# A change to a kernel

A Trainium2 kernel in Tile. Each change is traced through the code before it is run; then its result is given, and at the end why.

## The inputs

From the reference program:

~~~python
D_MODEL = 2048
BATCH = 1
SEQ = 512
DEPTH = 2
N_MIXERS = 2
N_NSA_LAYERS = (DEPTH + N_MIXERS - 1) // N_MIXERS
N_HGRN_LAYERS = DEPTH // N_MIXERS
RMS_EPS = 1e-6
NEG = -1e30
BIG = 1e30
NSA_HEADS = 16
NSA_KV_GROUPS = 4
NSA_HEAD_DIM = 128
NSA_REP = NSA_HEADS // NSA_KV_GROUPS
CMP_BLOCK = 32
CMP_STRIDE = 16
CMP_HIDDEN = NSA_HEAD_DIM
SEL_BLOCK = 64
SEL_TOPK = 16
WINDOW = 512
Q_BLOCK = 128
SEL_Q_CHUNK = 16
ROPE_THETA = 500000.0
ROPE_DIM = NSA_HEAD_DIM // 4
NSA_KVW = NSA_KV_GROUPS * NSA_HEAD_DIM
NSA_IN = NSA_HEADS * NSA_HEAD_DIM + 6 * NSA_KVW + 3 * NSA_HEADS + NSA_HEADS * NSA_HEAD_DIM
HGRN_HEADS = 16
HGRN_F_DIM = 128
HGRN_I_DIM = D_MODEL // HGRN_HEADS
HGRN_CHUNK = 32
HGRN_IN = 2 * HGRN_HEADS * HGRN_F_DIM + 2 * HGRN_HEADS * HGRN_I_DIM
kernel_name = "nsa_hgrn2_interleaved_hybrid"
_drawn_inputs = setup_inputs
def setup_inputs(seed: int = 0) -> dict:
    key = jax.random.key(seed)
    ks = jax.random.split(key, 20)
    f32 = jnp.float32
    D, d, l = D_MODEL, NSA_HEAD_DIM, CMP_BLOCK
    offset = jax.random.randint(ks[0], (BATCH,), 0, 4096, dtype=jnp.int32)
    positions = offset[:, None] + jnp.arange(SEQ, dtype=jnp.int32)[None, :]
    return {
        "x": jax.random.normal(ks[1], (BATCH, SEQ, D), f32),
        "positions": positions,
        "norm_w": 1.0 + 0.01 * jax.random.normal(ks[2], (DEPTH, D), f32),
        "final_norm_w": 1.0 + 0.01 * jax.random.normal(ks[3], (D,), f32),
        "nsa_w_in": jax.random.normal(ks[4], (N_NSA_LAYERS, D, NSA_IN), f32) * D ** -0.5,
        "nsa_ck_pos": 0.02 * jax.random.normal(ks[5], (N_NSA_LAYERS, l, d), f32),
        "nsa_ck_w1": jax.random.normal(ks[6], (N_NSA_LAYERS, l, d, CMP_HIDDEN), f32) * (l * d) ** -0.5,
        "nsa_ck_w2": jax.random.normal(ks[7], (N_NSA_LAYERS, CMP_HIDDEN, d), f32) * CMP_HIDDEN ** -0.5,
        "nsa_cv_pos": 0.02 * jax.random.normal(ks[8], (N_NSA_LAYERS, l, d), f32),
        "nsa_cv_w1": jax.random.normal(ks[9], (N_NSA_LAYERS, l, d, CMP_HIDDEN), f32) * (l * d) ** -0.5,
        "nsa_cv_w2": jax.random.normal(ks[10], (N_NSA_LAYERS, CMP_HIDDEN, d), f32) * CMP_HIDDEN ** -0.5,
        "nsa_w_out": jax.random.normal(ks[11], (N_NSA_LAYERS, NSA_HEADS * d, D), f32) * (NSA_HEADS * d) ** -0.5,
        "hgrn_w_in": jax.random.normal(ks[12], (N_HGRN_LAYERS, D, HGRN_IN), f32) * D ** -0.5,
        "hgrn_lb_logits": jax.random.normal(ks[13], (N_HGRN_LAYERS, HGRN_HEADS * HGRN_F_DIM), f32),
        "hgrn_gnorm_w": 1.0 + 0.01 * jax.random.normal(ks[14], (N_HGRN_LAYERS, HGRN_I_DIM), f32),
        "hgrn_w_out": jax.random.normal(ks[15], (N_HGRN_LAYERS, HGRN_HEADS * HGRN_I_DIM, D), f32) * (HGRN_HEADS * HGRN_I_DIM) ** -0.5,
    }
def setup_inputs(seed=0):
    import zlib
    import numpy as np
    out = dict(_drawn_inputs(seed))
    spreads = {}
    factors = {'norm_w': 7.409,
     'final_norm_w': 34.64,
     'nsa_ck_pos': 8.0,
     'nsa_cv_pos': 36.403,
     'hgrn_gnorm_w': 63.072}
    for name, (base, spread) in spreads.items():
        noise = np.random.default_rng([zlib.crc32(name.encode()), seed]).standard_normal(out[name].shape)
        drawn = base * np.exp(spread * noise) if base else spread * noise
        out[name] = __import__('jax').numpy.asarray(drawn.astype(out[name].dtype))
    for name, factor in factors.items():
        out[name] = (out[name] * factor).astype(out[name].dtype)
    return out
~~~

## The kernel

This version passes the check below. Parts that the changes do not touch are left out, as marked.

~~~python
import math
from contextlib import ExitStack
import numpy as np
import concourse.bass as bass
import concourse.tile as tile
# ... lines 6 to 11 stand in the diff
ALU = mybir.AluOpType
PSUM = bass.MemoryType.PSUM
S = 512
D = 2048
NT = S // 128
KT = D // 128
EPS = 1e-6
NEG = -1e30
HD = 128
GROUPS = 4
REP = 4
N_HEADS = 16
# ... lines 24 to 26 left out
NSA_Q, NSA_KC, NSA_VC, NSA_KS, NSA_VS, NSA_KW, NSA_VW, NSA_GL, NSA_Z = (
# ... lines 28 to 33 left out
def two_pi_parts(bits=12, n=3):
    out, rest = [], 2 * math.pi
    for _ in range(n):
        e = math.floor(math.log2(abs(rest))) + 1 - bits
        p = math.floor(rest / 2.0 ** e) * 2.0 ** e
        out.append(p)
        rest -= p
    return out
class Trunk:
    def __init__(self, ctx, tc, aps):
        self.tc, self.nc, self.ctx = tc, tc.nc, ctx
        self.__dict__.update(aps)
        pool = lambda name, bufs, **k: ctx.enter_context(tc.tile_pool(name=name, bufs=bufs, **k))
        self.consts = pool("consts", 1)
        self.wpool = pool("weights", 3)
        self.work = pool("work", 2)
        self.pproj = pool("pproj", 2, space=PSUM)
# ... lines 51 to 54 left out
    def copy(self, out, in_):
        self.flip ^= 1
        if self.flip:
            self.nc.scalar.copy(out, in_)
        else:
            self.nc.vector.tensor_copy(out, in_)
    def split(self, x, hi, lo):
        self.nc.scalar.copy(hi, x)
        self.nc.vector.tensor_tensor(out=lo, in0=x, in1=hi.bitcast(F32), op=ALU.subtract)
    def load_split(self, ap, shape, tags=("whi", "wlo")):
        raw = self.wpool.tile(shape, F32, name="raw", tag="raw")
        self.nc.sync.dma_start(raw, ap)
        parts, n = [], shape[1] // 2
        for i in range(2):
            hi = self.wpool.tile([128, n, shape[2]], F32R, name=tags[0], tag=tags[0], bufs=5)
            lo = self.wpool.tile([128, n, shape[2]], F32R, name=tags[1], tag=tags[1], bufs=5)
            self.split(raw[:, i * n:(i + 1) * n, :], hi, lo)
            parts += [(hi[:, k, :], lo[:, k, :]) for k in range(n)]
        return parts
    def proj(self, w, c0):
        acc = self.pproj.tile([128, S], F32, name="acc", tag="acc")
        for c in range(2):
            src = w[c * 1024:(c + 1) * 1024, c0:c0 + 128].rearrange("(k p) n -> p k n", p=128)
            for k, (hi, lo) in enumerate(self.load_split(src, [128, 8, 128])):
                kt = c * 8 + k
                first, last = kt == 0, kt == KT - 1
                self.nc.tensor.matmul(acc, hi, self.hhi[:, kt, :], start=first, stop=False)
                self.nc.tensor.matmul(acc, hi, self.hlo[:, kt, :], start=False, stop=False)
                self.nc.tensor.matmul(acc, lo, self.hhi[:, kt, :], start=False, stop=last)
        return acc
    def proj_pair(self, w, ca, cb):
        mm = self.nc.tensor.matmul
        units = []
        for c0, tags in ((ca, ("whi", "wlo")), (cb, ("ohi", "olo"))):
            parts = []
            for c in range(2):
                src = w[c * 1024:(c + 1) * 1024, c0:c0 + 128].rearrange("(k p) n -> p k n", p=128)
                parts += self.load_split(src, [128, 8, 128], tags)
            units.append((self.pproj.tile([128, S], F32, name="acc", tag="acc"), parts))
        for half in range(2):
            ts = slice(half * 256, (half + 1) * 256)
            for acc, parts in units:
                for kt, (hi, lo) in enumerate(parts):
                    mm(acc[:, ts], hi, self.hhi[:, kt, ts], start=kt == 0, stop=False)
                    mm(acc[:, ts], hi, self.hlo[:, kt, ts], start=False, stop=False)
                    mm(acc[:, ts], lo, self.hhi[:, kt, ts], start=False, stop=kt == KT - 1)
        return units[0][0], units[1][0]
    def out_proj(self, w, h0, og, tiles=range(NT), then=None):
# ... lines 103 to 105 left out
        for e in range(8):
            es = slice(e * 256, (e + 1) * 256)
            src = w[h0 * 128:(h0 + n) * 128, es].rearrange("(k p) n -> p k n", p=128)
            parts = self.load_split(src, [128, n, 256])
            for t0 in tiles[::2]:
                acc = self.pproj.tile([128, S], F32, name="acc", tag="acc").rearrange("p (t n) -> p t n", t=2)
                for t in range(2):
                    ts = slice((t0 + t) * 128, (t0 + t + 1) * 128)
                    for i, k in enumerate(order):
                        hi, lo = parts[k]
                        ohi, olo = (o[:, ts] for o in og[k])
                        nc.tensor.matmul(acc[:, t, :], ohi, hi, start=i == 0, stop=False)
                        nc.tensor.matmul(acc[:, t, :], ohi, lo, start=False, stop=False)
                        nc.tensor.matmul(acc[:, t, :], olo, hi, start=False, stop=i == n - 1)
                xs = self.x_all[:, t0:t0 + 2, es]
                nc.vector.tensor_tensor(out=xs, in0=acc, in1=xs, op=ALU.add)
                if then and e % 2:
                    then(t0, e // 2)
                    then(t0 + 1, e // 2)
    def transpose4(self, src, dst):
        p = self.ptr.tile([128, 4, 128], F32, name="pt", tag="pt")
        for j in range(4):
# ... lines 128 to 134 stand in the diff
        p = self.ptr.tile([128, 4, 128], F32, name="pt", tag="pt")
        self.nc.tensor.transpose(p[:, 0, :n], t, self.ident[:n, :n])
        self.nc.vector.tensor_copy(dst, p[:, 0, :n])
    def setup(self, ncon):
        self.ncon = ncon
        with self.tc.tile_pool(name="setuptmp", bufs=1) as tmp:
            self._setup(tmp)
            self.rope_tables()
    def _setup(self, tmp):
        nc, consts = self.nc, self.consts
        rows = tmp.tile([2 * KT, 128], F32, name="nwrows")
        nc.sync.dma_start(rows, self.norm_w.rearrange("l (k p) -> (l k) p", p=128))
        self.x_all = consts.tile([128, NT, D], F32, name="x_all")
        self.x_sb = [self.x_all[:, t, :] for t in range(NT)]
        for t in range(NT):
# ... lines 150 to 154 left out
        pj = self.pj = tmp.tile([128, 128], F32, name="pj")
        nc.gpsimd.iota(pj, pattern=[[-1, 128]], base=0, channel_multiplier=1,
                       allow_small_or_imprecise_dtypes=True)
        self.ident = consts.tile([128, 128], F32, name="ident")
        nc.vector.tensor_scalar(self.ident, pj, 0.0, None, op0=ALU.is_equal)
        self.causal = self.ncon.tile([128, S], F32, name="causal")
        nc.vector.memset(self.causal[:, :384], 0.0)
        nc.vector.tensor_scalar(self.causal[:, 384:], pj, 0.0, NEG, op0=ALU.is_lt, op1=ALU.mult)
        self.cmask = self.ncon.tile([128, NT, 32], F32, name="cmask")
        nc.gpsimd.iota(self.cmask, pattern=[[128, NT], [-CSTRIDE, 32]], base=-(CBLOCK - 1),
                       channel_multiplier=1, allow_small_or_imprecise_dtypes=True)
        nc.vector.tensor_scalar(self.cmask, self.cmask, 0.0, NEG, op0=ALU.is_lt, op1=ALU.mult)
        self.nw = consts.tile([128, 2 * KT], F32, name="nw")
        self.flip_rows(rows, 2 * KT, self.nw)
# ... lines 169 to 175 stand in the diff
    def _rope_tables(self, work):
        nc, consts = self.nc, self.consts
        R = 32
        rt = lambda name, tag="rope_b": work.tile([R, S], F32, name=name, tag=tag)
        row = work.tile([R, 16], F32, name="invrow", tag="small_a")
        for j, v in enumerate(INV_FREQ):
            nc.vector.memset(row[:, j:j + 1], v)
        pick = work.tile([R, 16], F32, name="pick", tag="small_b")
        pick2 = work.tile([R, 16], F32, name="pick2", tag="small_b")
        nc.vector.tensor_scalar(pick, self.pj[:R, :16], 0.0, None, op0=ALU.is_equal)
        nc.vector.tensor_scalar(pick2, self.pj[:R, :16], 16.0, None, op0=ALU.is_equal)
        nc.vector.tensor_tensor(out=pick, in0=pick, in1=pick2, op=ALU.add)
        nc.vector.tensor_tensor(out=pick, in0=pick, in1=row, op=ALU.mult)
        inv = work.tile([R, 1], F32, name="inv", tag="small_c")
        nc.vector.tensor_reduce(inv, pick, axis=mybir.AxisListType.X, op=ALU.add)
        sgn = work.tile([R, 1], F32, name="sgn", tag="small_d")
        nc.vector.tensor_scalar(sgn, self.pj[:R, 15:16], 0.0, None, op0=ALU.is_gt)
        nc.vector.tensor_scalar(sgn, sgn, 2.0, -1.0, op0=ALU.mult, op1=ALU.add)
# ... lines 194 to 206 stand in the diff
        nc.gpsimd.tensor_scalar(nh, n, 1.0 / 2048, magic, op0=ALU.mult, op1=ALU.add)
        nc.gpsimd.tensor_scalar(nh, nh, -magic, 2048.0, op0=ALU.add, op1=ALU.mult)
        nc.gpsimd.tensor_tensor(out=n, in0=n, in1=nh, op=ALU.subtract)
        for c in two_pi_parts():
            for part in (nh, n):
                w = rt("w")
                nc.gpsimd.tensor_scalar(w, part, -c, None, op0=ALU.mult)
                nc.gpsimd.tensor_tensor(out=r, in0=r, in1=w, op=ALU.add)
        lim = 3.1415925
        nc.gpsimd.tensor_scalar(r, r, -lim, lim, op0=ALU.max, op1=ALU.min)
        ra = rt("ra")
# ... lines 218 to 229 stand in the diff
        nc, work = self.nc, self.work
        rs = work.tile([128, 1], F32, name="rs", tag="rs")
        nc.vector.tensor_reduce(rs, self.ss[t], axis=mybir.AxisListType.X, op=ALU.add)
# ... lines 233 to 244 stand in the diff
            p = self.ptr.tile([128, 4, 128], F32, name="pt", tag="pt")
            if scale_on_pe:
                for j in range(4):
                    nc.tensor.matmul(p[:, j, :], xs[:, j * 128:(j + 1) * 128], diag, start=True, stop=True)
            else:
                xn = work.tile([128, S], F32, name="xn", tag="tmp", bufs=3)
                if c % 2:
                    nc.vector.tensor_scalar(xn, xs, rs, None, op0=ALU.mult)
                else:
                    nc.scalar.activation(xn, xs, AF.Copy, scale=rs)
                for j in range(4):
                    nc.tensor.transpose(p[:, j, :], xn[:, j * 128:(j + 1) * 128], self.ident)
            w = self.nw[:, layer * KT + c * 4:layer * KT + c * 4 + 4]
            y = work.tile([128, 4, 128], F32, name="y", tag="tmp", bufs=3)
            nc.vector.tensor_tensor(out=y, in0=p, in1=w[:, :, None].to_broadcast([128, 4, 128]), op=ALU.mult)
            self.split(y, self.hhi[:, c * 4:(c + 1) * 4, ts], self.hlo[:, c * 4:(c + 1) * 4, ts])
    def load_final_norm(self, pool, tags):
        fw = self.final_norm_w
        self.fw = []
        for c, tag in enumerate(tags):
            t = pool.tile([128, S], F32, name="fw", tag=tag)
            self.nc.sync.dma_start(t, bass.AP(tensor=fw.tensor, offset=fw.offset + c * S, ap=[[0, 128], [1, S]]))
            self.fw.append(t)
    def last_out_proj(self, w, h0, og, out):
        nc = self.nc
        n = len(og)
        src = w[h0 * 128:(h0 + n) * 128, :].rearrange("(k p) n -> p k n", p=128)
        for e in range(4):
            raw = self.wpool.tile([128, n, 512], F32, name="raw", tag="raw")
            nc.sync.dma_start(raw, src[:, :, e * 512:(e + 1) * 512])
            self.split(raw, self.hhi[:, e * n:(e + 1) * n, :], self.hlo[:, e * n:(e + 1) * n, :])
        for t in range(NT):
            ts = slice(t * 128, (t + 1) * 128)
            for e in range(4):
                acc = self.pproj.tile([128, S], F32, name="acc", tag="acc")
                for k in reversed(range(n)):
                    hi, lo = self.hhi[:, e * n + k, :], self.hlo[:, e * n + k, :]
                    ohi, olo = (o[:, ts] for o in og[k])
                    nc.tensor.matmul(acc, ohi, hi, start=k == n - 1, stop=False)
                    nc.tensor.matmul(acc, ohi, lo, start=False, stop=False)
                    nc.tensor.matmul(acc, olo, hi, start=False, stop=k == 0)
                xs = self.x_sb[t][:, e * 512:(e + 1) * 512]
                nc.vector.tensor_tensor(out=xs, in0=acc, in1=xs, op=ALU.add)
                self.square_sum(t, e)
                nc.vector.tensor_tensor(out=xs, in0=xs, in1=self.fw[e], op=ALU.mult)
            rs = self.rstd_of(t)
            for e in range(4):
                xs = self.x_sb[t][:, e * 512:(e + 1) * 512]
                if e % 2:
                    nc.scalar.activation(xs, xs, AF.Copy, scale=rs)
                else:
                    nc.vector.tensor_scalar(xs, xs, rs, None, op0=ALU.mult)
                if e % 2:
                    es = slice((e - 1) * 512, (e + 1) * 512)
                    nc.sync.dma_start(out[0, ts, es], self.x_sb[t][:, es])
# ... lines 300 to 310 stand in the diff
        self.copy(vt, acc)
        v = self.work.tile([128, NT, 128], F32, name=tag, tag=tag)
        self.transpose4(vt, v)
        return v
    def compress(self, cpool, w_in, c0, pos, w1, w2, rotate):
        nc, work = self.nc, self.work
        post = cpool.tile([128, CBLOCK], F32, name="post", tag="post")
        self.rows_to_cols(pos, CBLOCK, post)
        blk = [cpool.tile([128, 16, GROUPS, 32], F32, name=f"blk{i}", tag=f"blk{i}") for i in range(2)]
        accs = [lambda g=g: self.proj(w_in, c0 + g * 128) for g in range(GROUPS)]
        if rotate:
            pair = self.proj_pair(w_in, c0, c0 + 128)
            accs[:2] = [lambda: pair[0], lambda: pair[1]]
        for g in range(GROUPS):
            acc = accs[g]()
            kr = work.tile([128, S], F32, name="kr", tag="tmp", bufs=3)
            if rotate:
                self.rope(acc, kr)
            else:
                nc.scalar.copy(kr, acc)
            for i in range(2):
                nc.vector.tensor_tensor(
                    out=blk[i][:, :, g, :], in0=kr.rearrange("p (n l) -> p l n", l=16),
                    in1=post[:, i * 16:(i + 1) * 16, None].to_broadcast([128, 16, 32]), op=ALU.add)
        if rotate:
            self.gates(w_in)
        acc = self.pproj.tile([128, S], F32, name="acc", tag="acc")
        hid = acc[:, :GROUPS * NCMP].rearrange("p (g n) -> p g n", g=GROUPS)
        for c in range(4):
            raw = self.wpool.tile([128, 8, 128], F32, name="raw", tag="raw")
# ... lines 341 to 345 left out
        h = cpool.tile([128, GROUPS, 32], F32, name="hid", tag="hid")
        nc.vector.memset(h[:, :, NCMP:], 0.0)
        nc.scalar.activation(h[:, :, :NCMP], hid, AF.Silu)
        w2t = cpool.tile([128, 128], F32, name="w2t", tag="w2t")
        nc.sync.dma_start(w2t, w2)
        return h, w2t
    def gates(self, w_in):
        nc = self.nc
        acc = self.proj(w_in, NSA_GL)
        gs = self.work.tile([128, S], F32, name="gs", tag="tmp", bufs=3)
        nc.scalar.activation(gs[:48], acc[:48], AF.Sigmoid)
        p = self.ptr.tile([128, 4, 128], F32, name="pt", tag="pt")
        for j in range(NT):
            nc.tensor.transpose(p[:, j, :48], gs[:48, j * 128:(j + 1) * 128], self.ident[:48, :48])
        nc.vector.tensor_copy(self.gate, p[:, :, :48])
    def nsa(self):
# ... lines 362 to 368 stand in the diff
                                   self.nsa_ck_w2[0], True)
            p = self.ptr.tile([128, 4, 128], F32, name="pt", tag="pt")
            nc.tensor.matmul(p[:, 0, :], w2t, h.rearrange("p g n -> p (g n)"), start=True, stop=True)
            nc.vector.tensor_copy(self.kcmp.rearrange("p g n -> p (g n)"), p[:, 0, :])
            h, w2t = self.compress(cpool, w_in, NSA_VC, self.nsa_cv_pos[0], self.nsa_cv_w1[0],
# ... lines 374 to 399 stand in the diff
                            raw = self.att.tile([128, S], F32, name="oraw", tag="z") if r < 2 else \
                                work.tile([128, S], F32, name="oraw", tag="tmp", bufs=3)
                            nc.scalar.copy(raw, ov)
                            ov = raw
                        waiting.append((h, ov))
                    else:
                        self.gate_z(w_in, h, ov)
                    self.out_group(w_out, h)
            for h, ov in waiting:
                self.gate_z(w_in, h, ov)
            last = [self.og.pop(h) for h in range(12, 16)]
# ... lines 411 to 417 stand in the diff
        z = work.tile([128, S], F32, name="zs", tag="tmp", bufs=3)
        nc.scalar.activation(z, acc, AF.Silu)
        nc.vector.tensor_tensor(out=z, in0=ov, in1=z, op=ALU.mult)
        self.og[h] = self.split_o(z)
    def out_group(self, w_out, h):
        if h % 4 == 0 and h:
            self.out_proj(w_out, h - 4, [self.og.pop(i) for i in range(h - 4, h)])
    def attention(self, h, g, q, keys, vals):
        nc, work, att = self.nc, self.work, self.att
        scale = -(HD ** -0.5)
# ... lines 428 to 448 stand in the diff
            nc.vector.tensor_scalar(wt, sm, 1e-30, None, op0=ALU.max)
            nc.vector.reciprocal(wt, wt)
            nc.vector.tensor_tensor(out=wt, in0=wt, in1=self.gate[:, i, h::N_HEADS], op=ALU.mult)
            for b in range(3):
                a, e = cols[b]
# ... lines 454 to 469 stand in the diff
                for j in range(w):
                    b, s = divmod(b0 + j, i + 1)
                    nc.tensor.matmul(out, vals[b][:, s, :], pts[:, j, :], start=False, stop=b0 + j == nb - 1)
        return ov
    def split_o(self, o):
        hi = self.wpool.tile([128, S], F32R, name="ohi", tag="ohi", bufs=5)
        lo = self.wpool.tile([128, S], F32R, name="olo", tag="olo", bufs=5)
        self.split(o, hi, lo)
        return hi, lo
    def hgrn_setup(self, pool, work):
        nc = self.nc
        lg = work.tile([128, N_HEADS], F32, name="lg", tag="small_a")
        self.rows_to_cols(self.hgrn_lb_logits.rearrange("l (h p) -> (l h) p", p=128), N_HEADS, lg)
# ... lines 483 to 489 stand in the diff
        nc.vector.tensor_tensor(out=self.lb, in0=e, in1=e, op=ALU.subtract)
        self.oml = pool.tile([128, N_HEADS], F32, name="oml")
        nc.vector.tensor_scalar(self.oml, self.lb, -1.0, 1.0, op0=ALU.mult, op1=ALU.add)
        self.gw = pool.tile([128, 1], F32, name="gw")
        nc.sync.dma_start(self.gw, self.hgrn_gnorm_w.rearrange("l p -> p l"))
        si = work.tile([128, 128], I32, name="si", tag="mask_a")
        ti = work.tile([128, 128], I32, name="ti", tag="mask_b")
        nc.gpsimd.iota(si, pattern=[[0, 128]], base=0, channel_multiplier=1)
        nc.gpsimd.iota(ti, pattern=[[1, 128]], base=0, channel_multiplier=0)
# ... lines 499 to 518 stand in the diff
            nc.vector.memset(t, 0.0)
            self.attT.append(t)
    def hgrn(self, out):
# ... lines 522 to 534 stand in the diff
            self.out_proj(w_out, 12, [self.og.pop(12), self.og.pop(13)])
            self.last_out_proj(w_out, 14, [self.og.pop(14), self.og.pop(15)], out)
    def hgrn_head(self, w_in, w_out, h):
        nc, work, hp = self.nc, self.work, self.hp
        lb, oml = self.lb[:, h:h + 1], self.oml[:, h:h + 1]
        Q = hp.tile([128, S], F32, name="Q", tag="Q")
        K = hp.tile([128, S], F32, name="K", tag="K")
        f = hp.tile([128, S], F32, name="f", tag="f")
        cf, cq = HG_F + h * 128, HG_Q + h * 128
        acc, accq = self.proj_pair(w_in, cf, cq) if h == 0 else (self.proj(w_in, cf), None)
        nc.scalar.activation(f, acc, AF.Sigmoid)
        nc.scalar.activation(K, acc, AF.Sigmoid, scale=-1.0)
        nc.vector.tensor_scalar(f, f, oml, lb, op0=ALU.mult, op1=ALU.add)
        nc.vector.tensor_scalar(K, K, oml, None, op0=ALU.mult)
        acc = accq if h == 0 else self.proj(w_in, cq)
        nc.scalar.activation(Q, acc, AF.Sigmoid)
        nc.vector.tensor_tensor(out=Q, in0=acc, in1=Q, op=ALU.mult)
        acc = self.proj(w_in, HG_I + h * 128)
        it = work.tile([128, S], F32, name="it", tag="sw", bufs=1)
        self.copy(it, acc)
# ... lines 555 to 579 stand in the diff
                        nc.tensor.matmul(p[s0:s0 + hx, c, s0 + hx:s0 + 2 * hx], K[:, a:a + hx],
# ... lines 581 to 595 stand in the diff
            hx *= 2
        KT_ = hp.tile([128, 3, 128], F32, name="KT", tag="KT", bufs=1)
        p = self.ptr.tile([128, 4, 128], F32, name="pt", tag="pt")
        for c in range(3):
            nc.tensor.transpose(p[:, c, :], K[:, c * 128:(c + 1) * 128], self.ident)
        self.copy(KT_, p[:, :3, :])
        sp = self.pst.tile([128, 4, 128], F32, name="sp", tag="sp")
        for c in range(3):
            nc.tensor.matmul(sp[:, c, :], KT_[:, c, :], I[:, c, :], start=True, stop=True)
        st = hp.tile([128, 3, 128], F32, name="st", tag="st", bufs=1)
        nc.scalar.copy(st[:, 0, :], sp[:, 0, :])
        for c in (1, 2):
            nc.vector.scalar_tensor_tensor(st[:, c, :], st[:, c - 1, :], tot[:, c:c + 1], sp[:, c, :],
                                           op0=ALU.mult, op1=ALU.add)
        po = self.pho.tile([128, 4, 128], F32, name="po", tag="po")
        for c in range(NT):
            nc.tensor.matmul(po[:, c, :], attT[:, c, :], I[:, c, :], start=True, stop=c == 0)
            if c:
                nc.tensor.matmul(po[:, c, :], Q[:, c * 128:(c + 1) * 128], st[:, c - 1, :], start=False, stop=True)
        o = hp.tile([128, NT, 128], F32, name="o", tag="o")
        ss = hp.tile([128, NT], F32, name="hss", tag="hss")
        for c in range(NT):
            nc.scalar.activation(o[:, c, :], po[:, c, :], AF.Square, accum_out=ss[:, c:c + 1])
        nc.scalar.activation(ss, ss, AF.Sqrt, scale=1.0 / 128, bias=self.eps)
        nc.vector.reciprocal(ss, ss)
        for c in range(NT):
            nc.vector.tensor_scalar(o[:, c, :], po[:, c, :], ss[:, c:c + 1], None, op0=ALU.mult)
        acc = self.proj(w_in, HG_Z + h * 128)
        z = hp.tile([128, S], F32, name="zz", tag="zz")
        nc.scalar.activation(z, acc, AF.Sigmoid)
        nc.vector.tensor_tensor(out=z, in0=acc, in1=z, op=ALU.mult)
        self.out_group(w_out, h)
        p = self.ptr.tile([128, 4, 128], F32, name="pt", tag="pt")
        for c in range(NT):
            nc.tensor.transpose(p[:, c, :], o[:, c, :], self.ident)
        oz = work.tile([128, S], F32, name="oz", tag="tmp", bufs=3)
        nc.vector.scalar_tensor_tensor(oz, p.rearrange("p a b -> p (a b)"), self.gw, z, op0=ALU.mult, op1=ALU.mult)
        return self.split_o(oz)
def body(tc, out, **aps):
    with ExitStack() as ctx:
        t = Trunk(ctx, tc, aps)
        with tc.tile_pool(name="ncon", bufs=1) as ncon:
            t.setup(ncon)
# ... lines 639 to 643 left out
def kernel(**inputs):
# ... lines 645 to 648 left out
    for name in _INS:
        a = np.ascontiguousarray(inputs[name])
        arrays[f"in_{name}_dram"] = a
        aps[name] = nc.dram_tensor(f"in_{name}_dram", a.shape, mybir.dt.from_np(a.dtype),
# ... lines 653 to 658 left out
~~~

## The check

Each version is built for the chip and then run in the instruction-level simulator with its race detector on. The run must end, and the outputs must be finite and agree with the reference within bounds. A version can fail by a data race, a semaphore race, a deadlock, NaN or inf, wrong values, a read of memory that it has not written, or a refusal by the build. The simulator fills memory that was never written with NaN and refuses most reads of bytes that still belong to an earlier tile. Tile gives a tile its slot at its first write; tiles of one tag take their slots in the order in which the code first writes them, while other ready work may be reordered; a deadlock over slots is found when the kernel is built. The race detector takes semaphore waits and drains, with what follows from them, as order. Queue order serves between TensorE's matmuls and transposes, except in the row-tile case below; on another engine it does not order a compute instruction's write after an earlier compute instruction's read, whatever the distance. It also counts as data races, when nothing orders them, two engines on one PSUM bank and 32-partition quadrant, reads included; two matmuls from different row tiles of one tiling mode into one bank and quadrant; and two Pool instructions in which different Q7 cores both read or both write the same 16 partitions, the cores being counted from each operand's start partition. A wait on an engine's compute instruction covers its earlier compute instructions. Most reads of SBUF or PSUM bytes last written under another tensor's name are refused, padding included.

## Change 1, to the kernel above

~~~diff
--- before.py
+++ after.py
@@ -6,6 +6,7 @@
 from concourse import mybir
 F32 = mybir.dt.float32
 F32R = mybir.dt.float32r
+U8 = mybir.dt.uint8
 BF16 = mybir.dt.bfloat16
 I32 = mybir.dt.int32
 AF = mybir.ActivationFunctionType
@@ -128,7 +129,7 @@
             self.nc.tensor.transpose(p[:, j, :], src[:, j * 128:(j + 1) * 128], self.ident)
         self.copy(dst, p)
     def rows_to_cols(self, rows, n, dst):
-        t = self.work.tile([128, 128], F32, name="rows", tag="rows")
+        t = self.work.tile([32, 128], F32, name="rows", tag="rows", bufs=1)
         self.nc.sync.dma_start(t[:n], rows)
         self.flip_rows(t[:n], n, dst)
     def flip_rows(self, t, n, dst):
@@ -169,7 +170,7 @@
         for t in range(NT):
             for c in range(4):
                 self.square_sum(t, c)
-            self.norm(0, t, True)
+            self.norm(0, t, tmp)
     def rope_tables(self):
         with self.tc.tile_pool(name="ropetmp", bufs=2) as work:
             self._rope_tables(work)
@@ -194,13 +195,12 @@
         pos_i = work.tile([R, S], I32, name="pos_i", tag="rope_a")
         pos = self.positions
         nc.sync.dma_start(pos_i, bass.AP(tensor=pos.tensor, offset=pos.offset, ap=[[0, R], [1, S]]))
-        self.sin = self.ncon.tile([R, S], F32, name="sin")
-        self.cos = self.ncon.tile([R, S], F32, name="cos")
-        r = self.sin
+        self.rt = self.ncon.tile([96, S], F32, name="rt")
+        r = rt("r", "rope_d")
         nc.gpsimd.tensor_copy(r, pos_i)
         nc.gpsimd.tensor_scalar(r, r, inv, None, op0=ALU.mult)
         magic = 1.5 * 2.0 ** 23
-        n = self.cos
+        n = rt("n", "rope_e")
         nc.gpsimd.tensor_scalar(n, r, 1.0 / (2 * math.pi), magic, op0=ALU.mult, op1=ALU.add)
         nc.gpsimd.tensor_scalar(n, n, -magic, None, op0=ALU.add)
         nh = rt("nh", "rope_c")
@@ -218,12 +218,12 @@
         nc.vector.scalar_tensor_tensor(ra, r, -1.0, r, op0=ALU.mult, op1=ALU.max)
         half_pi = work.tile([R, 1], F32, name="half_pi", tag="small_e")
         nc.vector.memset(half_pi, math.pi / 2)
-        nc.scalar.activation(self.cos, ra, AF.Sin, scale=-1.0, bias=half_pi)
-        nc.scalar.activation(self.sin, r, AF.Sin, scale=sgn)
+        nc.scalar.activation(self.rt[:32], ra, AF.Sin, scale=-1.0, bias=half_pi)
+        nc.scalar.activation(self.rt[32:64], r, AF.Sin, scale=sgn)
     def square_sum(self, t, c):
         if c == 0:
             self.ss[t] = self.work.tile([128, 4], F32, name="ss", tag="ss", bufs=4)
-        junk = self.work.tile([128, S], BF16, name="junk", tag="rows")
+        junk = self.work.tile([128, S], BF16, name="junk", tag="junk", bufs=1)
         self.nc.scalar.activation(junk, self.x_sb[t][:, c * 512:(c + 1) * 512], AF.Square,
                                   accum_out=self.ss[t][:, c:c + 1])
     def rstd_of(self, t):
@@ -233,12 +233,12 @@
         nc.scalar.activation(rs, rs, AF.Sqrt, scale=1.0 / D, bias=self.eps)
         nc.vector.reciprocal(rs, rs)
         return rs
-    def norm(self, layer, t, scale_on_pe):
+    def norm(self, layer, t, scale_on_pe=None):
         nc, work = self.nc, self.work
         rs = self.rstd_of(t)
         ts = slice(t * 128, (t + 1) * 128)
         if scale_on_pe:
-            diag = work.tile([128, 128], F32, name="diag", tag="rows")
+            diag = scale_on_pe.tile([128, 128], F32, name="diag", tag="diag", bufs=2)
             nc.vector.tensor_scalar(diag, self.ident, rs, None, op0=ALU.mult)
         for c in range(4):
             xs = self.x_sb[t][:, c * 512:(c + 1) * 512]
@@ -300,11 +300,11 @@
     def rope(self, acc, q):
         nc = self.nc
         nc.scalar.copy(q, acc)
-        sw = self.work.tile([32, S], F32, name="sw", tag="sw", bufs=1)
-        nc.vector.stream_shuffle(sw, q[:32], [(i + 16) % 32 for i in range(32)])
-        nc.vector.tensor_tensor(out=sw, in0=sw, in1=self.sin, op=ALU.mult)
-        nc.vector.tensor_tensor(out=q[:32], in0=q[:32], in1=self.cos, op=ALU.mult)
-        nc.vector.tensor_tensor(out=q[:32], in0=q[:32], in1=sw, op=ALU.add)
+        sw = self.work.tile([64, S], F32, name="sw", tag="sw", bufs=1)
+        nc.vector.stream_shuffle(sw[32:], q[:32], [(i + 16) % 32 for i in range(32)])
+        nc.vector.tensor_tensor(out=sw[:32], in0=sw[32:], in1=self.rt[32:64], op=ALU.mult)
+        nc.vector.tensor_tensor(out=q[:32], in0=q[:32], in1=self.rt[:32], op=ALU.mult)
+        nc.vector.tensor_tensor(out=q[:32], in0=q[:32], in1=sw[:32], op=ALU.add)
     def values(self, w, c0, tag):
         acc = self.proj(w, c0)
         vt = self.work.tile([128, S], F32, name="vt", tag="tmp", bufs=3)
@@ -362,7 +362,7 @@
         nc, work, consts, tc = self.nc, self.work, self.consts, self.tc
         w_in, w_out = self.nsa_w_in[0], self.nsa_w_out[0]
         self.kcmp = self.ncon.tile([128, GROUPS, 32], F32, name="kcmp")
-        self.vcmp = self.ncon.tile([32, GROUPS, 128], F32, name="vcmp")
+        self.vcmp = self.rt[64:].rearrange("p (g e) -> p g e", g=GROUPS)
         self.gate = self.ncon.tile([128, NT, 48], F32, name="gate")
         with tc.tile_pool(name="cmp", bufs=1) as cpool:
             h, w2t = self.compress(cpool, w_in, NSA_KC, self.nsa_ck_pos[0], self.nsa_ck_w1[0],
@@ -374,26 +374,30 @@
                                    self.nsa_cv_w2[0], False)
             p = self.ptr.tile([128, 4, 128], F32, name="pt", tag="pt")
             for g in range(GROUPS):
-                nc.tensor.matmul(p[:32, g, :], h[:, g, :], w2t, start=True, stop=True)
-            nc.vector.tensor_copy(self.vcmp, p[:32])
+                nc.tensor.matmul(p[64:96, g, :], h[:, g, :], w2t, start=True, stop=True)
+            nc.vector.tensor_copy(self.vcmp, p[64:96])
         with ExitStack() as es:
             self.att = es.enter_context(tc.tile_pool(name="att", bufs=2))
             self.psc = es.enter_context(tc.tile_pool(name="psc", bufs=1, space=PSUM))
             self.pov = es.enter_context(tc.tile_pool(name="pov", bufs=1, space=PSUM))
             waiting = []
             for g in range(GROUPS):
-                keys = []
-                for c0, tag in ((NSA_KS, "ks"), (NSA_KW, "kw")):
+                keys = [self.att.tile([128, 32 + 2 * S], F32R, name=n, tag=n, bufs=1) for n in ("khi", "klo")]
+                self.split(self.kcmp[:, g, :], keys[0][:, :32], keys[1][:, :32])
+                for b, c0 in enumerate((NSA_KS, NSA_KW)):
                     acc = self.proj(w_in, c0 + g * 128)
-                    k = self.att.tile([128, S], F32, name=tag, tag=tag)
+                    k = work.tile([128, S], F32, name="kr", tag="tmp", bufs=3)
                     self.rope(acc, k)
-                    keys.append(k)
+                    hi, lo = (x[:, 32:].rearrange("p (j b s) -> p b j s", b=2, s=128)[:, b] for x in keys)
+                    self.split(k.rearrange("p (j s) -> p j s", s=128), hi, lo)
                 vals = [self.values(w_in, NSA_VS + g * 128, "vs"), self.values(w_in, NSA_VW + g * 128, "vw")]
                 for r in range(REP):
                     h = g * REP + r
                     acc = self.proj(w_in, NSA_Q + h * 128)
-                    q = self.att.tile([128, S], F32, name="q", tag="q")
-                    self.rope(acc, q)
+                    qr = work.tile([128, S], F32, name="qr", tag="tmp", bufs=3)
+                    self.rope(acc, qr)
+                    q = [self.att.tile([128, S], F32R, name=n, tag=n) for n in ("qhi", "qlo")]
+                    self.split(qr, *q)
                     ov = self.attention(h, g, q, keys, vals)
                     if g == GROUPS - 1:
                         if r < REP - 1:
@@ -411,7 +415,7 @@
             for tiles in ((0, 1), (2, 3)):
                 self.out_proj(w_out, 12, last, tiles, self.square_sum)
                 for t in tiles:
-                    self.norm(1, t, False)
+                    self.norm(1, t)
     def gate_z(self, w_in, h, ov):
         nc, work = self.nc, self.work
         acc = self.proj(w_in, NSA_Z + h * 128)
@@ -428,21 +432,32 @@
         ov = self.pov.tile([128, S], F32, name="ov", tag="ov")
         for i in range(NT):
             n = (i + 1) * 128
-            qt = q[:, i * 128:(i + 1) * 128]
-            sc = self.psc.tile([128, 3, S], F32, name="sc", tag="sc")
-            nc.tensor.matmul(sc[:, 0, :32], qt, self.kcmp[:, g, :], start=True, stop=True)
-            nc.tensor.matmul(sc[:, 1, :n], qt, keys[0][:, :n], start=True, stop=True)
-            nc.tensor.matmul(sc[:, 2, :n], qt, keys[1][:, :n], start=True, stop=True)
+            qhi, qlo = (x[:, i * 128:(i + 1) * 128] for x in q)
+            sc = self.psc.tile([128, 3 * S], F32, name="sc", tag="sc")
+            off = S - 288
+            for k0 in (0, 288, 800):
+                k1 = min(k0 + (288 if k0 == 0 else S), 32 + 2 * n)
+                if k0 < k1:
+                    dst = sc[:, off + k0:off + k1]
+                    nc.tensor.matmul(dst, qhi, keys[0][:, k0:k1], start=True, stop=False)
+                    nc.tensor.matmul(dst, qhi, keys[1][:, k0:k1], start=False, stop=False)
+                    nc.tensor.matmul(dst, qlo, keys[0][:, k0:k1], start=False, stop=True)
             p = att.tile([128, 32 + 2 * S], F32, name="p", tag="p")
             nm = att.tile([128, 3], F32, name="nm", tag="nm", bufs=4)
             sm = att.tile([128, 3], F32, name="sm", tag="sm", bufs=4)
             wt = att.tile([128, 3], F32, name="wt", tag="wt", bufs=4)
-            cols = [(0, 32), (32, 32 + n), (32 + n, 32 + 2 * n)]
-            masks = [self.cmask[:, i, :], self.causal[:, S - n:], self.causal[:, S - n:]]
+            cols = [(2 * n, 2 * n + 32), (0, n), (n, 2 * n)]
+            tiles = lambda x: x.rearrange("p (j s) -> p j s", s=128)
+            pairs = sc[:, off + 32:].rearrange("p (j b s) -> p b j s", b=2, s=128)
+            causal = tiles(self.causal[:, S - n:])
             for b in (1, 2, 0):
                 a, e = cols[b]
-                nc.vector.tensor_tensor_reduce(out=p[:, a:e], in0=sc[:, b, :e - a], in1=masks[b], scale=scale,
-                                               scalar=1e20 if b == 0 else 1e38, op0=ALU.add, op1=ALU.min,
+                if b:
+                    out, src, mask = tiles(p[:, a:e]), pairs[:, b - 1, :i + 1], causal
+                else:
+                    out, src, mask = p[:, a:e], sc[:, off:off + 32], self.cmask[:, i, :]
+                nc.vector.tensor_tensor_reduce(out=out, in0=src, in1=mask, scale=scale,
+                                               scalar=1e38 if b else 1e20, op0=ALU.add, op1=ALU.min,
                                                accum_out=nm[:, b:b + 1])
                 nc.scalar.activation(p[:, a:e], p[:, a:e], AF.Exp, scale=-1.0, bias=nm[:, b:b + 1],
                                      accum_out=sm[:, b:b + 1])
@@ -454,16 +469,16 @@
                 nc.vector.tensor_scalar(p[:, a:e], p[:, a:e], wt[:, b:b + 1], None, op0=ALU.mult)
             out = ov[:, i * 128:(i + 1) * 128]
             pc = self.ptr.tile([128, 4, 128], F32, name="pt", tag="pt")
-            nc.tensor.transpose(pc[:32, 0, :], p[:, :32], self.ident)
-            pcs = att.tile([32, 128], F32, name="pcs", tag="pcs", bufs=1)
-            self.copy(pcs, pc[:32, 0, :])
-            nc.tensor.matmul(out, self.vcmp[:, g, :], pcs, start=True, stop=False)
+            nc.tensor.transpose(pc[:96, 0, :], p[:, 2 * n - 64:2 * n + 32], self.ident)
+            pcs = att.tile([96, 128], F32, name="pcs", tag="pcs", bufs=1)
+            self.copy(pcs[64:], pc[64:96, 0, :])
+            nc.tensor.matmul(out, self.vcmp[:, g, :], pcs[64:], start=True, stop=False)
             nb = 2 * (i + 1)
             for b0 in range(0, nb, 4):
                 w = min(4, nb - b0)
                 pt = self.ptr.tile([128, 4, 128], F32, name="pt", tag="pt")
                 for j in range(w):
-                    c = 32 + (b0 + j) * 128
+                    c = (b0 + j) * 128
                     nc.tensor.transpose(pt[:, j, :], p[:, c:c + 128], self.ident)
                 pts = att.tile([128, 4, 128], F32, name="pts", tag="pts", bufs=3)
                 self.copy(pts[:, :w, :], pt[:, :w, :])
@@ -483,7 +498,7 @@
         e = work.tile([128, N_HEADS], F32, name="lbe", tag="small_b")
         nc.vector.tensor_tensor(out=e, in0=lg, in1=lg, op=ALU.subtract)
         nc.scalar.activation(e, e, AF.Exp)
-        r = work.tile([128, N_HEADS], F32, name="lbr", tag="small_b")
+        r = work.tile([128, N_HEADS], F32, name="lbr", tag="small_c")
         nc.vector.reciprocal(r, e)
         nc.vector.tensor_tensor(out=e, in0=e, in1=r, op=ALU.mult)
         self.lb = pool.tile([128, N_HEADS], F32, name="lb")
@@ -499,20 +514,29 @@
         xr = work.tile([128, 128], I32, name="xr", tag="mask_c")
         nc.vector.tensor_tensor(out=xr, in0=si, in1=ti, op=ALU.bitwise_xor)
         self.lmask = {}
-        m = pool.tile([128, 128], I32, name="lm0")
-        nc.vector.tensor_scalar(m, xr, 0, None, op0=ALU.is_equal)
-        self.lmask[0] = m
         hx = 1
         while hx <= 16:
-            m = pool.tile([128, 128], I32, name=f"lm{hx}")
+            mask = pool.tile([128, 64], U8, name=f"lm{hx}")
             a = work.tile([128, 128], I32, name="ma", tag="mask_d")
+            m = work.tile([128, 128], I32, name="mb", tag="mask_e")
             nc.vector.tensor_scalar(a, xr, hx, None, op0=ALU.is_ge)
             nc.vector.tensor_scalar(m, xr, 2 * hx, None, op0=ALU.is_lt)
             nc.vector.tensor_tensor(out=m, in0=m, in1=a, op=ALU.mult)
-            nc.vector.tensor_tensor(out=a, in0=ti, in1=si, op=ALU.is_gt)
-            nc.vector.tensor_tensor(out=m, in0=m, in1=a, op=ALU.mult)
-            self.lmask[hx] = m
+            self.lmask[hx] = mask.rearrange("p (m h) -> p m h", h=hx)
+            nc.vector.tensor_copy(self.lmask[hx], m.rearrange("p (m two h) -> p m two h", two=2, h=hx)[:, :, 1, :])
             hx *= 2
+        self.pick = []
+        for r in (None, 0, 1):
+            a = work.tile([128, 128], I32, name="pa", tag="mask_d")
+            b = work.tile([128, 128], F32, name="pb", tag="mask_e")
+            if r is None:
+                nc.vector.memset(b, 1.0)
+            else:
+                nc.vector.tensor_scalar(a, ti, 3, None, op0=ALU.bitwise_and)
+                nc.vector.tensor_scalar(b, a, r, None, op0=ALU.is_equal)
+            e = pool.tile([128, 128], F32R, name=f"pick{r}")
+            nc.vector.tensor_copy(e, b)
+            self.pick.append(e)
         self.attT = []
         for i in range(2):
             t = pool.tile([128, NT, 128], F32, name=f"attT{i}")
@@ -522,13 +546,13 @@
         nc, work, tc = self.nc, self.work, self.tc
         w_in, w_out = self.hgrn_w_in[0], self.hgrn_w_out[0]
         with ExitStack() as es:
+            hc = es.enter_context(tc.tile_pool(name="hgc", bufs=1))
+            with tc.tile_pool(name="hgtmp", bufs=1) as tmp:
+                self.hgrn_setup(hc, tmp)
             self.hp = hp = es.enter_context(tc.tile_pool(name="hg", bufs=2))
-            hc = es.enter_context(tc.tile_pool(name="hgc", bufs=1))
             self.plv = es.enter_context(tc.tile_pool(name="plv", bufs=2, space=PSUM))
             self.pst = es.enter_context(tc.tile_pool(name="pst", bufs=1, space=PSUM))
             self.pho = es.enter_context(tc.tile_pool(name="pho", bufs=1, space=PSUM))
-            with tc.tile_pool(name="hgtmp", bufs=2) as tmp:
-                self.hgrn_setup(hc, tmp)
             for h in range(N_HEADS):
                 self.og[h] = self.hgrn_head(w_in, w_out, h)
             self.load_final_norm(hp, ("f", "K", "Q", "I"))
@@ -555,25 +579,56 @@
         I = hp.tile([128, S], F32, name="I", tag="I").rearrange("p (c i) -> p c i", c=NT)
         self.transpose4(it, I)
         attT = self.attT[h % 2]
-        def full_level():
-            p = self.plv.tile([128, NT, 128], F32, name="lv", tag="lv")
-            for c in range(NT):
-                cs = slice(c * 128, (c + 1) * 128)
-                nc.tensor.matmul(p[:, c, :], K[:, cs], Q[:, cs], start=True, stop=True)
+        def summed(w, parts):
+            n = w.shape[1]
+            whi = hp.tile([128, S], F32R, name="Whi", tag="Whi", bufs=1)[:, :n]
+            wlo = hp.tile([128, S], F32R, name="Wlo", tag="Wlo", bufs=1)[:, :n]
+            self.split(w, whi, wlo)
+            width = n // len(parts)
+            p = self.plv.tile([128, S], F32, name="lv", tag="lv")[:, :width]
+            for i, e in enumerate(parts):
+                cs = slice(i * width, (i + 1) * width)
+                nc.tensor.matmul(p, e, whi[:, cs], start=i == 0, stop=False)
+                nc.tensor.matmul(p, e, wlo[:, cs], start=False, stop=i == len(parts) - 1)
             return p
-        def keep(p, mask):
-            nc.vector.copy_predicated(attT, mask[:, None, :].to_broadcast([128, NT, 128]), p)
-        p = full_level()
+        def near(hx):
+            w = hp.tile([128, S], F32, name="w", tag="w", bufs=1)
+            if hx == 0:
+                nc.vector.tensor_tensor(out=w, in0=K, in1=Q, op=ALU.mult)
+                return summed(w, self.pick[:1])
+            if hx == 1:
+                w = w[:, :256]
+                nc.vector.tensor_tensor(out=w, in0=K[:, 0::2], in1=Q[:, 1::2], op=ALU.mult)
+                return summed(w, self.pick[:1])
+            q = Q.rearrange("p (m four) -> p m four", four=4)[:, :, 2:]
+            k = K.rearrange("p (m four) -> p m four", four=4)
+            for i in range(2):
+                nc.vector.tensor_tensor(out=w[:, i * 256:(i + 1) * 256].rearrange("p (m two) -> p m two", two=2),
+                                        in0=q, in1=k[:, :, i:i + 1].to_broadcast([128, 128, 2]), op=ALU.mult)
+            return summed(w, self.pick[1:])
+        p = near(0)
         nc.vector.tensor_tensor(out=Q, in0=Q, in1=f, op=ALU.mult)
-        keep(p, self.lmask[0])
+        nc.vector.copy_predicated(attT, self.ident.bitcast(I32)[:, None, :].to_broadcast([128, NT, 128]),
+                                  p.rearrange("p (c t) -> p c t", c=NT))
         tot = f
         hx = 1
         while hx < 128:
             nb = S // (2 * hx)
-            if hx <= 16:
-                p = full_level()
+            t2 = tot.rearrange("p (m two) -> p m two", two=2)
+            q4 = Q.rearrange("p (m two h) -> p m two h", two=2, h=hx)
+            k4 = K.rearrange("p (m two h) -> p m two h", two=2, h=hx)
+            if hx <= 2:
+                lv = near(hx).rearrange("p (m h) -> p m h", h=hx)
             else:
-                p = self.plv.tile([128, NT, 128], F32, name="lv", tag="lv")
+                p = self.plv.tile([128, S], F32, name="lv", tag="lv")
+            if 2 < hx <= 16:
+                n = nb // NT
+                lv = p[:, :S // 2].rearrange("p (m h) -> p m h", h=hx)
+                for c in range(NT):
+                    ms = slice(c * n, (c + 1) * n)
+                    nc.tensor.matmul(lv[:, ms], K[:, c * 128:(c + 1) * 128], q4[:, ms, 1, :], start=True, stop=True)
+            elif hx > 16:
+                p = p.rearrange("p (c t) -> p c t", c=NT)
                 for s0 in range(0, 128, 2 * hx):
                     for c in range(NT):
                         a = c * 128 + s0
@@ -581,15 +636,15 @@
                                          Q[:, a + hx:a + 2 * hx], start=True, stop=True)
                     nc.scalar.copy(attT[s0:s0 + hx, :, s0 + hx:s0 + 2 * hx],
                                    p[s0:s0 + hx, :, s0 + hx:s0 + 2 * hx])
-            t2 = tot.rearrange("p (m two) -> p m two", two=2)
-            q4 = Q.rearrange("p (m two h) -> p m two h", two=2, h=hx)
-            k4 = K.rearrange("p (m two h) -> p m two h", two=2, h=hx)
             nc.vector.tensor_tensor(out=q4[:, :, 1, :], in0=q4[:, :, 1, :],
                                     in1=t2[:, :, 0:1].to_broadcast([128, nb, hx]), op=ALU.mult)
             nc.vector.tensor_tensor(out=k4[:, :, 0, :], in0=k4[:, :, 0, :],
                                     in1=t2[:, :, 1:2].to_broadcast([128, nb, hx]), op=ALU.mult)
             if hx <= 16:
-                keep(p, self.lmask[hx])
+                nc.vector.copy_predicated(
+                    attT.rearrange("p c (m two h) -> p c m two h", two=2, h=hx)[:, :, :, 1, :],
+                    self.lmask[hx][:, None].to_broadcast([128, NT, 64 // hx, hx]),
+                    lv.rearrange("p (c m) h -> p c m h", c=NT))
             nt = hp.tile([128, nb], F32, name=f"tot{hx}", tag=f"tot{hx}", bufs=1)
             nc.vector.tensor_tensor(out=nt, in0=t2[:, :, 0], in1=t2[:, :, 1], op=ALU.mult)
             tot = nt
~~~

### Trace

1. The hunks in the diff's order.
- `U8` is added.
- `rows` shrinks to `[32,128]` with bufs=1, and `junk` gets its own tag.
- `norm` takes a pool, and `diag` lives in `setuptmp`.
- `cos` and `sin` become `self.rt[:32]` and `[32:64]`; `r` and `n` become temporaries `rope_d` and `rope_e`.
- `rope` works through `sw[64,S]`.
- `vcmp` becomes `self.rt[64:]`.
- The keys become F32R `khi`/`klo` of 1056 columns, and `q` becomes `qhi`/`qlo`.
- `attention` gets an interleaved score layout over three banks and puts the compressed probabilities last in `p`.
- `hgrn_setup` builds U8 half masks and `pick`, with its pools reordered.
- `hgrn_head` takes levels 0, 1, 2 by products and selector matmuls, and levels 4 to 16 at half width.

2. Rows and norm. Callers pass n = 32 (`post`) and 16 (`lg`), so 32 rows suffice. `self.norm(0, t, tmp)` runs inside `setuptmp`, still open, and the later `self.norm(1, t)` takes the transpose branch. Closed.

3. Rope tables. The local lambda `rt` and the attribute `self.rt` are different names. `r` and `n` are each allocated once. `activation(self.rt[32:64], r, ..., scale=sgn)` reads partitions 0-31 and writes 32-63; input and output have separate start partitions.

In `rope`, `sw[32+i] = q[(i+16)%32]` is multiplied by `rt[32+i]`, both inputs in quadrant 1, with the result in `sw[:32]`. The next two operations pair quadrant 0 with quadrant 0. The Trainium skill's hang rule concerns two SBUF inputs starting in different quadrants, and no instruction here has that.

4. `vcmp`. Who writes `rt[64:96]` before the read? `matmul(p[64:96, g, :], h[:, g, :], w2t)` has K=128 and M=32, so it is column tile 64; then `tensor_copy(self.vcmp, p[64:96])` stays on partitions 64-95. The bytes keep the name `rt`. In attention, `matmul(out, self.vcmp[:, g, :], pcs[64:])` has both operands at 64, so row tile 64 with K=32.

Does it meet another row tile in `ov`'s bank? The other matmuls there are K=128, a different tiling mode, and every K=32 one sits at 64. No pair of row tiles of one mode arises.

5. `pcs`. The transpose takes `p[:, 2n-64:2n+32]`: i=0 gives 192..288, i=3 gives 960..1056. All were written, since `cols` fills 0..2n+32. Output rows 64..95 are columns 2n..2n+31, the compressed part. Only `pcs[64:]` is written and read.

6. Scores, off = 224.
- i=0, n=128: k 0..288 goes to `sc[224:512]`, bank 0; 288<288 is false.
- i=1: 288..544 goes to 512..768, bank 1.
- i=2: 288..800 fills bank 1.
- i=3: 800..1056 goes to 1024..1280, bank 2.

Each group stays in one bank, with one `start=True` per bank followed by two accumulating matmuls, so no second clear falls inside an open group. `pairs` starts at 256 and 1280 columns make j=5. Pair (j,b) sits at 256+256j+128b, matching key column 32+256j+128b plus 224. Key writes go through `x[:, 32:].rearrange(...)[:, b]`, shape [128,4,128], the same as `k` viewed by j; b=0 is KS, matching `vals[0]` through `divmod`. The causal slice `S-n:` ends with the triangle on tile i. The layout agrees.

7. F32R operands. `split` writes hi and lo as F32R for `kcmp`, both key streams and `qr`, and both sides of each score matmul are F32R. Dropping lo·lo matches the projections' scheme, so the error stays small.

8. Could slots cycle? `khi` at group g+1 waits for group g's accesses to it, the `split` operations and the matmuls, all earlier in program order. For `tmp` in the last group, `oraw` (r=2) holds one of three slots while `qr` and then the `zs` tiles use the others; each of those ends before the next needs a slot. Strict rotation would trouble it, but it would already have blocked the earlier sequence `oraw, zs, zs, zs`, whose third `zs` needs `oraw`'s slot; slots come from the free ones. No cycle.

9. Space, bytes per partition. Shared: consts about 98976 (x_all, hhi, hlo, ident, nw), weights 53248, work 18112 after (18624 before, with vs and vw). NSA before: ncon 9984, att 31872, total 212704. NSA after: ncon 5888, att 36224, total 212448. HGRN after: hg 35904, hgc 6112, total 212352; `hgtmp` closes before `hg` opens. The parts of consts left out are equal on both sides. Both new peaks lie below the old NSA peak, which built.

10. `hgrn_setup`. With bufs=1, `e` (small_b) is read while `r` lives; `r` moved to `small_c`, so there is no cycle. `ma` and `mb` are used up within each trip. For `r is None`, `a` is never written and takes no slot; `b` is memset. `ti & 3` runs on int32 like the xor.

The mask is `hx <= s^t < 2hx` at t in the second half; bit hx of s is then clear, so dropping `is_gt` loses nothing. Shape [128, 64/hx, hx] matches the sliced `m`.

11. Near levels.
- hx=0: all-ones sum of K·Q before Q is multiplied by f, kept on the diagonal; `ident.bitcast(I32)` is 0x3f800000 or 0.
- hx=1: column m holds k[2m]·q[2m+1], 256 columns.
- hx=2: w halves i=0,1 hold k[4m+i]·q[4m+2+h]; `pick[1]` feeds rows s%4==0 and `pick[2]` rows s%4==1. Four matmuls share one group, with start only at the first.
- `w`, `Whi`, `Wlo` have one slot each, and each `summed` ends before the next writes.

12. Levels 4 to 16. hx=4: nb=64, n=16, and chunk c writes 64 columns. hx=16: nb=16, n=4, again 64. Each matmul has `start=True, stop=True` on disjoint columns. Score matmuls precede the Q and K updates in the code, so dependencies keep the old values. `copy_predicated` has out, mask and data all [128,4,64/hx,hx], three free dimensions; data is PSUM, mask and out SBUF at partition 0. hx 32 and 64 keep their code.

13. Weighing. No step ended in a fault. The riskiest new access is the compressed product at partitions 64-95, closed by `pcs[64:]` and `self.vcmp` both starting at 64 with written rows. What remains is the build's view of the U8 mask with three free dimensions, and the thin space margin. The forecast is a pass.

Verdict before the run: it passes the check (chance of passing: 83 in 100).

### Result

The version passed the check.

## Why change 1 passed

A near version deadlocked:

~~~text
DeadlockException: Deadlock detected!
Tile acc_10437 (needed by I-10448, InstMatmult from kernel.py::82) is waiting for a slot of tag 'acc' (without tag= or offset=, a tile's tag is its name) of pool 'pproj' (bufs=2); all of that tag's slots are held by acc_10217, acc_10238.
Tile lbr_10098 (needed by I-10099, InstReciprocal from kernel.py::502) is waiting for a slot of tag 'small_b' of pool 'hgtmp' (bufs=1); all of that tag's slots are held by lbe_10095.
[cut]
~~~

From that version to this one (the hunks that bear on the fault; 9 others are left out):

~~~diff
--- before.py
+++ after.py
@@ -499,5 +499,5 @@
         nc.vector.tensor_tensor(out=e, in0=lg, in1=lg, op=ALU.subtract)
         nc.scalar.activation(e, e, AF.Exp)
-        r = work.tile([128, N_HEADS], F32, name="lbr", tag="small_b")
+        r = work.tile([128, N_HEADS], F32, name="lbr", tag="small_c")
         nc.vector.reciprocal(r, e)
         nc.vector.tensor_tensor(out=e, in0=e, in1=r, op=ALU.mult)
~~~

The easiest place to break was `hgrn_setup`. Change 1 opens `hgtmp` with `bufs=1` instead of `bufs=2`, so two live tiles of one tag no longer fit. `e` (`lbe`, tag `small_b`) is written before `r`, then read by `nc.vector.reciprocal(r, e)` and again by `nc.vector.tensor_tensor(out=e, in0=e, in1=r, op=ALU.mult)` and by the subtraction into `self.lb`. Its slot therefore cannot be released before `r` is first written.

The line that keeps this right is `r = work.tile([128, N_HEADS], F32, name="lbr", tag="small_c")`, a tag with its own slot.

The near version has `tag="small_b"` there, and its message names exactly this: `lbr_10098`, needed by `InstReciprocal`, waits for `small_b` of `hgtmp`, all held by `lbe_10095`. The rule, that a tile gets its slot at first write and the slot is freed only after its last access, comes from the language's slot allocation, and the message confirms it. In the kernel before change 1 the same tag was safe because `bufs=2` gave two slots.

The `acc_10437` wait is likely a consequence: the message does not link the two, but `hg` opens after `hgtmp`, so the `proj_pair` consumers probably could not proceed.

The trace in hindsight. Step 10 decided it: "`e` (small_b) is read while `r` lives; `r` moved to `small_c`" is the dependency that the near version's message shows. The space sums recount: 212704 before, 212448 and 212352 after. The score banks, the `p[:, 2 * n - 64:2 * n + 32]` ranges and the 64 columns per chunk also agree. The equality of the unprinted parts of the constants in step 9 rests on left-out lines. The run settles the doubts left in step 13: the U8 mask with three free dimensions was accepted and the space sufficed in the build. It settles nothing about the chip (not run).

To carry over. When a change lowers a pool's `bufs`, list for each shared tag the tiles that are live together, and check that a tile still read after the next one's first write has a slot or tag of its own.
